# A change to a kernel

A Trainium2 kernel in Tile. Each change is traced through the code before it is run; then its result is given, and at the end why.

## The inputs

From the reference program:

~~~python
D_MODEL = 1024
BATCH = 1
SEQ = 256
DEPTH = 2
DEC_BATCH = 1
DEC_SEQ = 1024
PAST_LEN = 512
GRID_W = 64
HEAD_DIM = 64
N_Q_HEADS = 8
N_KV_HEADS = 2
Q_PER_KV = N_Q_HEADS // N_KV_HEADS
ATTN_W = N_Q_HEADS * HEAD_DIM
KV_W = N_KV_HEADS * HEAD_DIM
Q_BLOCK = 128
ROPE_THETA = 10000.0
ATTN_SCALE = HEAD_DIM ** -0.5
HY_W = 512
HY_SHORT = 3
HY_BANDS = 16
HY_EMB = 2 * HY_BANDS + 1
HY_FH = 64
HY_DECAY_MIN = math.log(100.0) / 1.5
HY_DECAY_MAX = math.log(100.0) / 0.3
LRU_W = 512
LRU_BLOCKS = 8
LRU_BS = LRU_W // LRU_BLOCKS
LRU_CONV = 4
LRU_C = 8.0
D_MIX = ATTN_W + HY_W + LRU_W
PROJ_SIZES = (ATTN_W, KV_W, KV_W, ATTN_W, HY_W, HY_W, HY_W, HY_W, LRU_W, LRU_W)
D_PROJ = sum(PROJ_SIZES)
PROJ_SPLITS = tuple(int(s) for s in np.cumsum(PROJ_SIZES)[:-1])
EPS = 1e-6
F32 = jnp.float32
kernel_name = 'hymba_flow_hybrid_step'
~~~

The reference program's inputs, by name, type and shape:

~~~text
x_prompt: float32 [1, 256, 1024]
x_sample: float32 [1, 1024, 1024]
cache_k: float32 [1, 2, 512, 2, 64]
cache_v: float32 [1, 2, 512, 2, 64]
state_lru: float32 [1, 2, 2, 512]
c: float32 [1, 1024]
c_ctx: float32 [1024]
norm_g: float32 [2, 1024]
w_ada: float32 [2, 1024, 3072]
b_ada: float32 [2, 3072]
w_in: float32 [2, 1024, 4352]
q_norm_g: float32 [2, 64]
k_norm_g: float32 [2, 64]
hy_short_w: float32 [2, 3, 1536]
hy_short_b: float32 [2, 1536]
hy_filt_w1: float32 [2, 33, 64]
hy_filt_b1: float32 [2, 64]
hy_filt_w2: float32 [2, 64, 64]
hy_filt_b2: float32 [2, 64]
hy_filt_w3: float32 [2, 64, 1024]
hy_filt_freq: float32 [2, 2, 64]
hy_filt_decay: float32 [2, 1024]
hy_bias: float32 [2, 512]
lru_conv_w: float32 [2, 4, 512]
lru_conv_b: float32 [2, 512]
lru_wa: float32 [2, 2, 8, 64, 64]
lru_ba: float32 [2, 2, 512]
lru_wx: float32 [2, 2, 8, 64, 64]
lru_bx: float32 [2, 2, 512]
lru_lambda: float32 [2, 2, 512]
w_out: float32 [2, 1536, 1024]
final_g: float32 [1024]
~~~

## The kernel

This version passes the check below. Parts that the changes do not touch are left out, as marked.

~~~python
import math
from contextlib import ExitStack
import numpy as np
import concourse.bass as bass
import concourse.tile as tile
from concourse import mybir
from concourse._compat import with_exitstack
F32 = mybir.dt.float32
F16 = mybir.dt.float16
AF = mybir.ActivationFunctionType
ALU = mybir.AluOpType
AX = mybir.AxisListType
ADD, SUB, MUL, MAX, MIN = ALU.add, ALU.subtract, ALU.mult, ALU.max, ALU.min
P = 128
DEPTH = 2
D = 1024
NL = 1024
NP = 256
T = NL + NP
PAST = 512
NK = PAST + NL + NP
GAP = 1026
W5 = 1288
CH = ((0, 512), (512, 512), (1024, 256))
KT = 8
NMIX = 12
SW = 256.0
SH = 16.0
ISU = 1.0 / (SW * SH)
EPS = 1e-6
MAGIC = 12582912.0
MSC = 16.0
PSH = 8.0 * 12.0 * math.log(2.0)
TWO_PI_HI = 6.28125
TWO_PI_LO = 2.0 * math.pi - 6.28125
# ... lines 36 to 38 left out
TILES = (["k", "v"] + [f"q{h}{g}" for g in range(2) for h in "ab"] + [f"ga{i}" for i in range(4)]
         + [f"hy{n}{i}" for n in "0123" for i in range(4)] + [f"lx{i}" for i in range(4)]
         + [f"gl{i}" for i in range(4)])
TIDX = {n: i for i, n in enumerate(TILES)}
PRM = {}
SPLIT = (("AG", "GV", "AG", "AV", "GG", "AG"), ("VG", "AV", "VG", "VV", "AG", "VV"))
WENG = {"l": "G", "h": "G", "k": "G", "v": "G", "q": "G", "g": "G", "o": "G"}
BUFS = {"h": 8, "f": 4, "a": 8, "y": 8, "by": 6, "ld": 4, "bn": 4, "ba": 2, "wr": 2, "wh": 6, "acc": 2, "s": 2, "o": 2, "m": 2}
R_FS, R_FS1, R_H0, R_H1, R_FM, N_G = 2.0, 3.0, 2.0, 3.0, 1.2, (4, 2)
R_L, R_L3 = 2.2, 1.6
LAST = 2
CE = "V"
XE, SE = "GVVV", "GVG"
QE, BE = "V", "VVVVGGGGGG"
HLO = ((1, 3), (1, 2, 3))
def _prm(name, n):
    PRM[name] = (sum(v[1] for v in PRM.values()), n)
# ... lines 56 to 58 left out
NPRM = sum(v[1] for v in PRM.values())
@with_exitstack
def hybrid_step(ctx, tc, xT, cT, w_ada, w_in, w_out, prm, fpk, w1, w2, w3, decay, ck, cv, wlru,
# ... lines 62 to 64 left out
    cp = ctx.enter_context(tc.tile_pool(name="cp", bufs=1))
    sp = ctx.enter_context(tc.tile_pool(name="sp", bufs=1))
    wp = ctx.enter_context(tc.tile_pool(name="wp", bufs=2))
    sm = ctx.enter_context(tc.tile_pool(name="sm", bufs=2))
    ps = ctx.enter_context(tc.tile_pool(name="ps", bufs=2, space=bass.MemoryType.PSUM))
    dr = ctx.enter_context(tc.tile_pool(name="dr", bufs=1, space=bass.MemoryType.DRAM))
    V, A, G, PE = nc.vector, nc.scalar, nc.gpsimd, nc.tensor
    uid = [0]
    ENG = {"V": V, "G": G}
    def nm(s):
        uid[0] += 1
        return f"{s}_{uid[0]}"
    def S(tag, shape=(P, W5), dt=F32):
        return sp.tile(list(shape), dt, tag=tag, name=nm(tag), bufs=BUFS[tag])
    def Y():
        return S("y", (P, 4, 256))
    def B(tag, shape=(P, 512), dt=F32):
        return S(tag, shape, dt)
    def PS(tag, shape=(P, 512)):
        return ps.tile(list(shape), F32, tag=tag, name=nm(tag), bufs=BUFS[tag])
    def load(dst, src):
        return nc.sync.dma_start(dst, src)
    def stt(out, a, s, b, o0=MUL, o1=ADD, eng=None):
        (eng or V).scalar_tensor_tensor(out, a, s, b, o0, o1)
    def tt(out, a, b, op, eng=None):
        (eng or V).tensor_tensor(out, a, b, op)
    def act(out, a, f, scale=1.0, bias=0.0):
        A.activation(out, a, f, bias=bias, scale=scale)
    def weave(main, *sides):
        have = [0.0] * len(sides)
        for _ in main:
            for i, (g, rate) in enumerate(sides):
                have[i] += rate
                while have[i] >= 1.0:
                    have[i] -= 1.0
                    next(g, None)
    def drain(*gens):
        for g in gens:
            for _ in g:
                pass
    def chain(*gens):
        for g in gens:
            yield from g
    def const(name, shape, src, dt=F32):
        t = cp.tile(list(shape), dt, name=name)
        load(t, src)
        return t
    eps_t = cp.tile([P, 1], F32, name="eps_t")
    V.memset(eps_t, EPS)
    lr_sp = cp.tile([P, DEPTH, 2, 8], F32, name="lr_sp")
    ninv = cp.tile([P, DEPTH, 2, 4], F32, name="ninv")
    Hd = dr.tile([DEPTH, P, 2560], F16, name="Hd")
    modv = cp.tile([P, DEPTH, 24, 2], F32, name="modv")
    sh_t = cp.tile([P, DEPTH, 8, 2], F32, name="sh_t")
    sc_t = cp.tile([P, DEPTH, 8, 2], F32, name="sc_t")
    gt_t = cp.tile([P, DEPTH, 8, 2], F32, name="gt_t")
    fin_t = cp.tile([P, 8], F32, name="fin_t")
    hba = cp.tile([P, DEPTH, 16], F32, name="hba")
    Hl = dr.tile([DEPTH, 2, 8, P, 2, 256], F32, name="Hl")
    Hp = dr.tile([DEPTH, 2, 2, P, 2, 256], F32, name="Hp")
    Xs = dr.tile([KT, P, T], F32, name="Xs")
    Qd = dr.tile([2, 2, 2, P, T], F16, name="Qd")
    Md = dr.tile([8, P, 2, T], F16, name="Md")
    k1 = [cp.tile([P, NK], F16, name=f"k1{g}") for g in range(2)]
    k2 = [cp.tile([P, NK], F16, name=f"k2{g}") for g in range(2)]
    va = [cp.tile([P, NK // P, 2, 65], F16, name=f"va{g}") for g in range(2)]
# ... lines 131 to 134 left out
    def pv(l, name, i=0):
        o, n = PRM[name]
        return pr[:, l, o + i:o + i + 1]
    def pvs(l, name):
        o, n = PRM[name]
        return pr[:, l, o:o + n]
    def small_params():
        V.tensor_scalar(fin_t, pvs(0, "final"), -0.5, None, MUL)
        for l in range(DEPTH):
            o = PRM["qga"][0]
            V.tensor_scalar(pr[:, l, o:o + 3], pr[:, l, o:o + 3], -0.5, None, MUL)
            V.tensor_scalar(hba[:, l, :], pr[:, l, PRM["ba"][0]:PRM["ba"][0] + 16], 0.5, None, MUL)
            e = sm.tile([P, 8], F32, name=nm("e"), tag="e0")
            y = sm.tile([P, 8], F32, name=nm("y"), tag="e1")
            y2 = sm.tile([P, 8], F32, name=nm("y2"), tag="e2")
            z = sm.tile([P, 8], F32, name=nm("z"), tag="e3")
            lam = pvs(l, "lam")
            act(e, lam, AF.Abs)
            act(e, e, AF.Exp, scale=-1.0)
            V.tensor_scalar(y, e, 2.0, None, ADD)
            V.reciprocal(y, y)
            tt(y, y, e, MUL)
            tt(y2, y, y, MUL)
            V.memset(z, 1.0 / 23.0)
            for n in range(21, 0, -2):
                tt(z, z, y2, MUL)
                V.tensor_scalar(z, z, 1.0 / n, None, ADD)
            tt(z, z, y, MUL)
            V.tensor_scalar(y, lam, -1.0, 0.0, MUL, MAX)
            stt(z, z, 2.0, y)
            V.tensor_scalar(lr_sp[:, l, 0], z, -4.0, None, MUL)
            V.tensor_scalar(lr_sp[:, l, 1], z, 4.0, None, MUL)
    def hidden_load():
        w12 = B("ld", (P, 2, P))
        w1_t, w2_t = w12[:33, 0], w12[:, 1]
        load(w1_t, w1)
        load(w2_t, w2)
        ft = [S("a") for _ in range(3)]
        for i, t in enumerate(ft):
            n = min(1024, 2560 - 1024 * i)
            load(t[:33, :n], feats[:, 1024 * i:1024 * i + n])
        return w1_t, w2_t, ft
    def filter_hidden(keep, w1_t, w2_t, ft):
        fbias = sm.tile([P, 8], F32, name="fbias", tag="e0")[:, 0:2]
        tt(fbias, fp[:, 0:2], fp[:, 2:4], MUL)
        ts = [S("h") for _ in range(5)]
        rhs = [ft[c // 2][:33, 512 * (c % 2):512 * (c % 2) + 512] for c in range(5)]
        for st, wt in ((0, w1_t), (1, w2_t)):
            for c, t in enumerate(ts):
                y, k = t[:, :512], t[:, 512:1024]
                p = PS("m")
                PE.matmul(p, wt, rhs[c], start=True, stop=True)
                act(y, p, AF.Identity, scale=fp[:, 2 + st:3 + st], bias=fbias[:, st:st + 1])
                G.tensor_scalar(k, y, 1.0 / (2.0 * math.pi), MAGIC, MUL, ADD)
                G.tensor_scalar(k, k, 1.0, -MAGIC, MUL, ADD)
            for c, t in enumerate(ts):
                y, k = t[:, :512], t[:, 512:1024]
                stt(y, k, -TWO_PI_HI, y)
                stt(y, k, -TWO_PI_LO, y)
                ENG[CE].tensor_scalar(y, y, 3.1415925, -3.1415925, MIN, MAX)
                act(k, y, AF.Sin)
                rhs[c] = k
        for c, t in enumerate(ts):
            hs = B("by" if c < 2 else "ld", (P, 2, 512), F16)
            act(hs[:, 0], rhs[c], AF.Copy, scale=SH)
            stt(hs[:, 1], rhs[c], SH, hs[:, 0], MUL, SUB)
            keep.append(hs)
    def keep_hidden(keep):
        for c, hs in enumerate(keep):
            for l in range(DEPTH):
                load(Hd[l, :, 512 * c:512 * c + 512].rearrange("(x r) c -> r x c", x=2), hs[64 * l:64 * l + 64])
    def butterfly16(u, v, gs):
# ... lines 207 to 231 left out
        s = Y()
        tt(s[:, 0:2], u0[:, 0:2], u1[:, 0:2], ADD, ENG[BE[0]])
        tt(s[:, 2:4], u0[:, 2:4], u1[:, 2:4], ADD, ENG[BE[1]])
        yield
        tt(u0[:, 0:2], u0[:, 0:2], u1[:, 0:2], SUB, ENG[BE[2]])
        tt(u0[:, 2:4], u0[:, 2:4], u1[:, 2:4], SUB, ENG[BE[3]])
        yield
        d, t = u0, u1
        tt(t[:, 0:2], s[:, 0:2], s[:, 2:4], ADD, ENG[BE[4]])
        tt(s[:, 2:4], s[:, 0:2], s[:, 2:4], SUB, ENG[BE[5]])
        yield
        tt(s[:, 0], t[:, 0], t[:, 1], ADD, ENG[BE[6]])
        tt(s[:, 1], t[:, 0], t[:, 1], SUB, ENG[BE[7]])
        gs.update({0: (s[:, 0], s[:, 1]), 4: (s[:, 2], s[:, 3])})
        tt(t[:, 2], d[:, 1], d[:, 3], SUB, ENG[BE[8]])
        tt(t[:, 3], d[:, 1], d[:, 3], ADD, ENG[BE[9]])
        yield
        stt(d[:, 1], t[:, 2], C45, d[:, 0])
# ... lines 250 to 253 left out
    def pairs16(u, v):
        gs, n = {}, 0
        bf = butterfly16(u, v, gs)
        for q in (1, 7, 3, 5, 0, 4, 2, 6):
            while q not in gs or (n < 6 and q in (7, 3, 5)):
                if next(bf, 0) == 0:
                    break
                n += 1
                yield None
                if q in gs:
                    break
            yield q, gs[q]
    def spectrum(g, q, src):
        cn = B("ld", (P, 4, P))
        n = 4 if q == 0 else 3
        load(cn[:, :n], src[q, :, :n])
        m = (0, 1, 2, 3) if q == 0 else (0, 1, 1, 2)
        x = PS("m", (P, 2, 256))
        for o in range(2):
            PE.matmul(x[:, o], cn[:, m[2 * o]], g[0], start=True, stop=False)
            PE.matmul(x[:, o], cn[:, m[2 * o + 1]], g[1], start=False, stop=True)
        return x
    def filter_spectra(l):
        rows = slice(64 * l, 64 * l + 64)
        for hf in range(2):
            wr = B("by", (P, 2, 256))
            for x in range(2):
                load(wr[64 * x:64 * x + 64],
                     w3[rows].rearrange("p (w c) -> p w c", w=2)[:, :, 256 * hf:256 * hf + 256])
            w3_t = B("by", (P, 2, 2, 256), F16)
            act(w3_t[:, 0], wr, AF.Copy, scale=SW)
            stt(w3_t[:, 1], wr, SW, w3_t[:, 0], MUL, SUB)
            dec = B("by", (P, 2, 256))
            load(dec, bass.AP(tensor=decay.tensor, offset=decay.offset + l * 1024 + 256 * hf,
                              ap=[[0, P], [512, 2], [1, 256]]))
            for kind in (1, 0):
                nb = (16, 4)[kind]
                base = (0, 2048)[kind]
                F = [Y() for _ in range(nb // 4)]
                for b4 in range(nb // 4):
                    E = Y()
                    hd = B("ld", (P, 512), F16)
                    load(hd, Hd[l, :, base + 512 * b4:base + 512 * b4 + 512])
                    for j4 in range(4):
                        j = 4 * b4 + j4
                        bw = int(j >= nb // 2)
                        if j4 % 2 == 0:
                            p = PS("m", (P, 2, 256))
                        for x in range(2):
                            PE.matmul(p[:, j4 % 2], hd[:, P * j4:P * j4 + P], w3_t[:, x, bw],
                                      start=(x == 0), stop=(x == 1))
                        act(E[:, j4], dec[:, bw], AF.Exp, scale=ngt[:, 16 * kind + j:16 * kind + j + 1])
                        if j4 % 2 == 1:
                            tt(F[b4][:, j4 - 1:j4 + 1], p, E[:, j4 - 1:j4 + 1], MUL)
                            yield
                    if b4 == nb // 8 and nb == 16:
                        V.memset(F[b4][0:1, 0], 0.0)
                    if nb == 4:
# ... lines 312 to 318 left out
                tt(ac[:, 0], ac[:, 0], ac[:, 1], ADD)
                p = PS("m", (P, 2, 256))
                for i in range(2):
                    PE.matmul(p[:, 0, 2 * i:2 * i + 2], ac[:, 0, P * i:P * i + P], ones[:, :2], start=True, stop=True)
# ... lines 323 to 344 left out
                for step in gs:
# ... lines 346 to 350 left out
                    h = B("by", (P, 2, 256))
                    act(h, x, AF.Copy)
                    load((Hl, Hp)[kind][l, hf, q], h)
                    yield
    def ada(l):
        sc = cp.tile([P, KT, 2], F32, name=f"silu_c{l}") if l == 0 else ada.sc
        if l == 0:
            ada.sc = sc
            th = sm.tile([P, KT, 2], F32, name="th_c")
            act(th, cT_t, AF.Tanh, scale=0.5)
            V.tensor_scalar(th, th, 0.5, 0.5, MUL, ADD)
            tt(sc, th, cT_t, MUL)
        W = 1024 if l == 0 else 512
        for c in range(3072 // W):
            if l == 0:
                p = [PS("s"), PS("s")]
            else:
                p = [PS("acc")]
            for k in range(KT):
                wt = Y().rearrange("p a b -> p (a b)") if l == 0 else B("bn")
                load(wt[:, :W], w_ada[l, k, :, W * c:W * c + W])
                for i, pi in enumerate(p):
                    PE.matmul(pi[:2], sc[:, k], wt[:, 512 * i:512 * i + 512], start=(k == 0), stop=(k == KT - 1))
            for i, pi in enumerate(p):
                row = B("ba" if l == 0 else "bn")
                V.tensor_copy(row[:2, :512], pi[:2])
                pt = PS("o" if l == 0 else "acc")
                for j in range(4):
                    PE.transpose(pt[:, 2 * j:2 * j + 2], row[:2, P * j:P * j + P], ident[:2, :2])
                o = W // P * c + 4 * i
                b = pr[:, l, PRM["b_ada"][0] + o:PRM["b_ada"][0] + o + 4]
                tt(modv[:, l, o:o + 4], pt[:, :8].rearrange("p (a b) -> p a b", b=2),
                   b[:, :, None].to_broadcast([P, 4, 2]), ADD)
            if (c + 1) * W == 2048:
                ada_in(l)
            yield
        V.tensor_scalar(gt_t[:, l], modv[:, l, 16:24], 1.0 / SW, None, MUL)
    def ada_in(l):
        V.tensor_scalar(sh_t[:, l], modv[:, l, 0:8], SH, None, MUL)
        g = pvs(l, "norm_g")
        V.tensor_scalar(sc_t[:, l], modv[:, l, 8:16], 1.0, -0.5 * SH, ADD, MUL)
        tt(sc_t[:, l], sc_t[:, l], g[:, :, None].to_broadcast([P, 8, 2]), MUL)
    def rstd_m2(out, ss, n):
        t = rstd_ln(ss, n)
        act(t, t, AF.Exp, scale=-0.5)
        rstd_newton(out, ss, n, t)
    def rstd_ln(ss, n):
        t = B("bn")[:, :ss.shape[-1]]
        act(t, ss, AF.Ln, scale=1.0 / n, bias=eps_t)
        return t
    def rstd_newton(out, ss, n, t):
        y = B("bn")[:, :ss.shape[-1]]
        V.tensor_scalar(y, ss, 1.0 / n, EPS, MUL, ADD)
        tt(y, y, t, MUL)
        tt(y, y, t, MUL)
        stt(out, y, -3.0, t, ADD, MUL)
    class Squares:
        def __init__(self):
            self.acc = {c0: B("by") for c0, n in CH}
        def at(self, c0, n):
            return self.acc[c0][:, :n]
        def add(self, i, x, c0, n, eng):
            d = self.at(c0, n)
            if i == 0:
                act(d, x, AF.Square)
            else:
                sq = B("bn")[:, :n]
                act(sq, x, AF.Square)
                tt(d, d, sq, ADD, eng)
        def rstd_all(self, chunks):
            p, t = {}, {}
            for c0, n in chunks:
                p[c0] = PS("m")[:, :n]
                PE.matmul(p[c0], ones, self.at(c0, n), start=True, stop=True)
            for c0, n in chunks:
                t[c0] = rstd_ln(p[c0], D)
            for c0, n in chunks:
                act(t[c0], t[c0], AF.Exp, scale=-0.5)
            for c0, n in chunks:
                rstd_newton(self.at(c0, n), p[c0], D, t[c0])
                yield c0, n, self.at(c0, n)
        def rstd(self, c0, n):
            p = PS("m")
            PE.matmul(p[:, :n], ones, self.at(c0, n), start=True, stop=True)
            r = B("bn")
            rstd_m2(r[:, :n], p[:, :n], D)
            return r[:, :n]
    def make_h(l, h, xs, c0, n):
        s = 0 if c0 < NL else 1
        for i in range(KT):
            x = xs[i][:, c0:c0 + n]
            hi, lo = h[i][:, 0, c0:c0 + n], h[i][:, 1, c0:c0 + n]
            if l == 0:
                act(hi, x, AF.Identity, scale=sc_t[:, l, i, s:s + 1], bias=sh_t[:, l, i, s:s + 1])
                V.tensor_scalar(x, x, sc_t[:, l, i, s:s + 1], sh_t[:, l, i, s:s + 1], MUL, ADD)
            else:
                act(hi, x, AF.Copy)
            tt(lo, x, hi, SUB, V if i % 4 in HLO[l] else G)
    def h_tiles():
        return [S("h", (P, 2, W5), F16) for _ in range(KT)]
    def split_w(src, eng):
        raw = wp.tile([P, 512], F32, tag="wr", name=nm("wr"), bufs=BUFS["wr"])
        load(raw, src)
        hi = wp.tile([P, 512], F16, tag="wh", name=nm("wh"), bufs=BUFS["wh"])
        lo = wp.tile([P, 512], F16, tag="wl", name=nm("wl"), bufs=BUFS["wh"])
        if eng == "V":
            act(hi, raw, AF.Copy, scale=SW)
            stt(lo, raw, SW, hi, MUL, SUB)
        else:
            G.tensor_scalar(raw, raw, SW, 0.0, MUL, ADD)
            act(hi, raw, AF.Copy)
            tt(lo, raw, hi, SUB, G)
        return hi, lo
    class Weights:
        def __init__(self):
            self.todo, self.done, self.live = [], {}, []
            for l in range(DEPTH):
                hy = lambda i: [f"hy{n}{i}" for n in (2, 1, 0, 3)]
                names = [f"l{x}{i}" for i in range(4) for x in ("x", "g")]
                names = [n.replace("lg", "gl") for n in names]
                names += hy(0) + hy(1) + ["k", "v", "qa0", "qb0"] + hy(2) + hy(3) + ["qa1", "qb1"]
                names += [f"ga{i}" for i in range(4)] + list(range(KT))
                self.todo += [(l, n) for n in names]
            self.cap = BUFS["wh"]
        def pull(self, need=None):
            while self.todo:
                l, n = self.todo[0]
                size = 3 if isinstance(n, int) else 2
                if need not in self.done and need is not None:
                    pass
                elif sum(x[1] for x in self.live) + size > self.cap:
                    break
                self.todo.pop(0)
                self.live.append(((l, n), size))
                if isinstance(n, int):
                    v = [split_w(w_out[l, n, :, 512 * i:512 * i + 512], WENG["o"]) for i in (1, 2, 0)]
                else:
                    v = [split_w(w_in[l, TIDX[n], :, 512 * i:512 * i + 512], WENG[n[0]]) for i in range(2)]
                self.done[l, n] = v
        def get(self, l, n):
            self.pull((l, n))
            return self.done[l, n]
        def free(self, l, n):
            self.live = [x for x in self.live if x[0] != (l, n)]
            self.pull()
    W = Weights()
    def proj(w, h, c0, n):
        acc = PS("acc")
        for k in range(KT):
            for j, (wi, x) in enumerate(((0, 0), (0, 1), (1, 0))):
                PE.matmul(acc[:, :n], w[k // 4][wi][:, P * (k % 4):P * (k % 4) + P], h[k][:, x, c0:c0 + n],
                          start=(k == 0 and j == 0), stop=(k == KT - 1 and j == 2))
        return acc[:, :n]
    def inproj_steps(l, name, h, evac):
        w = W.get(l, name)
        for c0, n in CH:
            a = proj(w, h, c0, n)
            if c0 == NL:
                W.free(l, name)
            evac(c0, n, a)
            yield
    def raw_chunk(t, acc, n):
        act(t[:, :n], acc, AF.Copy, scale=ISU)
        return t[:, :n]
    def plain(dst):
        return lambda c0, n, a: act(dst[:, c0:c0 + n], a, AF.Copy, scale=ISU)
    def padded(dst):
        G.memset(dst[:, 0:1], 0.0)
        G.memset(dst[:, 1025:1027], 0.0)
        G.memset(dst[:, 1283:1285], 0.0)
        return lambda c0, n, a: act(dst[:, c0 + 1 + 2 * (c0 >= NL):c0 + 1 + 2 * (c0 >= NL) + n], a, AF.Copy, scale=ISU)
    def gated(dst):
        def f(c0, n, a):
            d = dst[:, c0:c0 + n]
            act(d, a, AF.Tanh, scale=0.5 * ISU)
            stt(d, d, 1.0, a, ADD, MUL)
        return f
    GS = 0.5 * ISU
    def conv(u, taps, bias):
        t = S("a")
        for a, b, o in ((0, NL, 0), (NL, T, GAP - NL)):
            act(t[:, a:b], u[:, a + o:b + o], AF.Identity, scale=taps[0], bias=bias)
            for j in range(1, len(taps)):
                stt(t[:, a:b], u[:, a + o + j:b + o + j], taps[j], t[:, a:b])
        return t
    def mix_split(m):
        mx = S("a", (P, 2, W5), F16)
        act(mx[:, 0, :T], m[:, :T], AF.Copy)
        tt(mx[:, 1, :T], m[:, :T], mx[:, 0, :T], SUB, G)
        return mx
    def park(i, m):
        for c0, n in CH:
            t = B("ba", (P, 2, 512), F16)
            act(t[:, 0, :n], m[:, c0:c0 + n], AF.Copy)
            tt(t[:, 1, :n], m[:, c0:c0 + n], t[:, 0, :n], SUB, G)
            load(Md[i, :, :, c0:c0 + n], t[:, :, :n])
    def lru_in(l, i, h, out):
        u, gate = S("f"), S("f")
        out.append((u, gate))
        wu, wg = W.get(l, f"lx{i}"), W.get(l, f"gl{i}")
        eu, eg = padded(u), gated(gate)
        for c0, n in CH:
            a = proj(wu, h, c0, n)
            if c0 == NL:
                W.free(l, f"lx{i}")
            eu(c0, n, a)
            yield
            a = proj(wg, h, c0, n)
            if c0 == NL:
                W.free(l, f"gl{i}")
            eg(c0, n, a)
            yield
    def lru_post(l, i, out):
        u, gate = out[i]
        xc = conv(u, [pv(l, "lw", 4 * i + j) for j in range(4)], pv(l, "lb", i))
        wt = B("ld", (P, 4, P))
        load(wt, wlru[l, i])
        yield
        st = []
        for d in range(2):
            ta, ti = S("a"), S("a")
            for c0, n in CH:
                for z, dst, bo_ in ((0, ta, 4 * d + i), (1, ti, 8 + 4 * d + i)):
                    p = PS("s")
                    PE.matmul(p[:, :n], wt[:, 2 * d + z], xc[:, c0:c0 + n], start=True, stop=True)
                    act(dst[:, c0:c0 + n], p[:, :n], AF.Tanh, scale=0.5, bias=hba[:, l, bo_:bo_ + 1])
                yield
            s_, n_ = lr_sp[:, l, 0, 4 * d + i:4 * d + i + 1], lr_sp[:, l, 1, 4 * d + i:4 * d + i + 1]
            a = S("a")
            act(a[:, :T], ta[:, :T], AF.Exp, scale=s_, bias=s_)
            act(ta[:, :T], ta[:, :T], AF.Tanh, scale=n_, bias=n_)
            a2 = S("a")
            tt(a2[:, :T], a[:, :T], a[:, :T], MUL, G)
            stt(ti[:, :T], ti[:, :T], 1.0, xc[:, :T], ADD, MUL)
            stt(ta[:, :T], a2[:, :T], 1.0, ta[:, :T], ADD, MUL)
            st.append((a, ta, ti))
            yield
        for d, (a, ta, ti) in enumerate(st):
            act(ta[:, :T], ta[:, :T], AF.Sqrt, scale=0.25)
        ys = []
        for d, (a, ta, ti) in enumerate(st):
            tt(ti[:, :T], ti[:, :T], ta[:, :T], MUL)
            h0 = pv(l, "h0", 4 * d + i)
            L, Q = slice(0, NL), slice(NL, T)
            if d:
                L, Q = slice(NL - 1, None, -1), slice(T - 1, NL - 1, -1)
# ... lines 597 to 599 left out
            load(newh[l, d, i], ta[:, e:e + 1])
            ys.append(ta)
            yield
        m = ys[0]
# ... lines 604 to 608 left out
    def hyena_in(l, hf, h, out):
        zs, xg = [], []
        for i in (2 * hf, 2 * hf + 1):
# ... lines 612 to 621 left out
            stt(cs[0][:, :T], cs[0][:, :T], GS, gate[:, :T], MUL, MUL)
            zs.append(cs[1])
            xg.append(cs[0])
        out.append((zs, xg))
    def hyena_post(l, hf, out):
        zs, xg = out[hf]
        zt = [Y() for _ in range(3)]
        for j in range(10):
            if j % 2 == 0:
                p = PS("m", (P, 2, 256))
            for i in range(2):
                PE.transpose(p[:, j % 2, P * i:P * i + P], zs[i][:, P * j:P * j + P], ident)
            if j % 2:
                act(zt[j // 4][:, j % 4 - 1:j % 4 + 1], p, AF.Copy)
                yield
        ys = [S("a") for _ in range(2)]
        pos = {0: 0, 4: 1, 2: 2, 6: 3, 1: 4, 7: 5, 3: 6, 5: 7}
        for kind in (1, 0):
# ... lines 640 to 652 left out
            for step in gs:
# ... lines 654 to 672 left out
                if q == 0:
                    V.tensor_copy(y[0:1], pr1[0:1])
                vp = PS("m", (P, 2, 256))
                for i in range(2):
                    for o in range(2):
                        PE.matmul(vp[:, i], y[:, o, P * i:P * i + P], iv[:, o], start=(o == 0), stop=(o == 1))
                act(vv[pos_k[q] // 2][:, pos_k[q] % 2], vp, AF.Copy)
                yield
            def C(q):
                return vv[pos_k[q] // 2][:, pos_k[q] % 2, :, 0:P]
            def Sn(q):
                return vv[pos_k[q] // 2][:, pos_k[q] % 2, :, P:2 * P]
            def CS(q):
                return vv[pos_k[q] // 2][:, pos_k[q] % 2]
# ... lines 687 to 752 left out
        for i in range(2):
            yield
            ch = 2 * hf + i
            y = ys[i]
            act(y[:, :NL], y[:, :NL], AF.Copy, scale=ninv[:, l, 0, ch:ch + 1])
            act(y[:, NL:T], y[:, NL:T], AF.Copy, scale=ninv[:, l, 1, ch:ch + 1])
            tt(y[:, :T], y[:, :T], xg[i][:, :T], MUL)
            yield
            park(ch, y)
    def ropes(c0, n):
        t = [B("ba") for _ in range(2)]
        for i in range(2):
            load(t[i][:, :n], rope[:, i, c0:c0 + n])
        return t[0][:, :n], t[1][:, :n]
    def head_rstd(srcs, kind, n):
        p = PS("s")
        for i, t in enumerate(srcs):
            sq = B("bn")
            act(sq[:, :n], t, AF.Square)
            PE.matmul(p[:, :n], bo[:, kind], sq[:, :n], start=(i == 0), stop=(i == len(srcs) - 1))
        r = B("bn")
        rstd_m2(r[:, :n], p[:, :n], 64)
        return r[:, :n]
    def kv(l, h):
        wk, wv = W.get(l, "k"), W.get(l, "v")
        def place(kk, c0, n):
            for g in range(2):
                for o in range(2):
                    src = slice(64 * o + 32 * g, 64 * o + 32 * g + 32)
                    load(k1[g][32 * o:32 * o + 32, c0:c0 + n], kk[src, 0, :n])
                    load(k1[g][64 + 32 * o:96 + 32 * o, c0:c0 + n], kk[src, 1, :n])
                    load(k2[g][32 * o:32 * o + 32, c0:c0 + n], kk[src, 0, :n])
        ckt = B("ba")
        load(ckt, ck[l])
        kc = S("f", (P, 2, PAST), F16)
        act(kc[:, 0], ckt, AF.Copy)
        tt(kc[:, 1], ckt, kc[:, 0], SUB, G)
        place(kc, 0, PAST)
        for g in range(2):
            cvt = B("ba", (P, 4, 64))
            load(cvt, cv[l, :, :, g])
            act(va[g][:, 0:4, 0, 0:64], cvt, AF.Copy)
            tt(va[g][:, 0:4, 1, 0:64], cvt, va[g][:, 0:4, 0, 0:64], SUB, G)
        for c0, n in CH:
            raw = S("f", (P, 2, 512))
            kk = S("f", (P, 2, 512), F16)
            x = proj(wk, h, c0, n)
            if c0 == NL:
# ... lines 801 to 805 left out
            if c0 < NL:
                sw = B("bn")
                load(sw[0:64, :n], x[64:128])
                load(sw[64:128, :n], x[0:64])
                cos, sin = ropes(c0, n)
                tt(x, x, cos, MUL)
                stt(sw[:, :n], sw[:, :n], sg, sin, MUL, MUL)
                tt(x, x, sw[:, :n], ADD)
            else:
                load(newk[l], x)
            act(kk[:, 0, :n], x, AF.Copy)
            tt(kk[:, 1, :n], x, kk[:, 0, :n], SUB, G)
            place(kk, PAST + c0, n)
# ... lines 819 to 823 left out
            if c0 >= NL:
                load(newv[l], v)
            p = PS("o", (P, 4, 2, 64))
            m = n // P
            for j in range(m):
                PE.transpose(p[:, j], v[:, P * j:P * j + P], ident)
            s0 = (PAST + c0) // P
            for g in range(2):
                dst = va[g][:, s0:s0 + m]
                act(dst[:, :, 0, 0:64], p[:, :m, g], AF.Copy)
                tt(dst[:, :, 1, 0:64], p[:, :m, g], dst[:, :, 0, 0:64], SUB)
    def queries(l, g, h):
        wa, wb = W.get(l, f"qa{g}"), W.get(l, f"qb{g}")
        for c0, n in CH:
            raw, pq = S("f", (P, 2, 512)), S("f", (P, 2, 2, 512), F16)
            a = proj(wa, h, c0, n)
            if c0 == NL:
# ... lines 841 to 851 left out
            if c0 < NL:
                cos, sin = ropes(c0, n)
                t0, t1 = B("bn")[:, :n], B("bn")[:, :n]
                tt(t0, b, sin, MUL)
                tt(t1, a, sin, MUL, ENG[QE])
                tt(a, a, cos, MUL)
                tt(b, b, cos, MUL)
                tt(a, a, t0, SUB)
                tt(b, b, t1, ADD)
            for o, q in enumerate((a, b)):
                d = pq[:, o]
                act(d[:, 0, :n], q, AF.Copy)
                tt(d[:, 1, :n], q, d[:, 0, :n], SUB, G)
                for x in range(2):
                    load(Qd[g, o, x, :, c0:c0 + n], d[:, x, :n])
    def q_load(pair):
        g = pair // 2
        q1, q2 = S("a", (P, 2, W5), F16), S("a", (P, 2, W5), F16)
        for e in range(2):
            r = 32 * ((2 * pair + e) % 4)
# ... lines 872 to 876 left out
        mxl = sm.tile([P, 16, 3], F32, tag="mxl", name=nm("mxl"))
        m = sm.tile([P, 20], F32, tag="mm", name=nm("mm"))
        return g, q1, q2, mxl, m
    def q_max(st, i):
# ... lines 881 to 883 left out
        if qt < 8:
            for c in range(3):
                p = PS("m")
                PE.matmul(p, lhs, k1[g][:, 512 * c:512 * c + 512], start=True, stop=True)
                V.tensor_reduce(mxl[:, 8 * e + qt, c:c + 1], p, AX.X, MAX)
        else:
            p = PS("m")
            PE.matmul(p[:, :NP], lhs, k1[g][:, PAST + NL:NK], start=True, stop=True)
            o = 16 + 2 * e + qt - 8
            V.tensor_reduce(m[:, o:o + 1], p[:, :NP], AX.X, MAX)
    def q_finish(st):
        g, q1, q2, mxl, m = st
        V.tensor_reduce(m[:, 0:16], mxl, AX.X, MAX)
        p = PS("o")
        PE.transpose(p[:20, :P], m, ident)
        mt = sm.tile([20, P], F16, tag="mt", name=nm("mt"))
        V.tensor_scalar(mt, p[:20, :P], -1.0 / MSC, PSH / MSC, MUL, ADD)
        for e in range(2):
            load(q2[64:65, e, 0:NL], mt[8 * e:8 * e + 8])
            load(q2[64:65, e, NL:T], mt[16 + 2 * e:18 + 2 * e])
    def scores(st, e, c0, last):
# ... lines 905 to 908 left out
        for s2 in range(0, ns, 2):
            p = PS("acc" if s2 % 4 else "s", (P, 2, 256))
            for j in range(2):
                kc = slice(P * (s0 + s2 + j), P * (s0 + s2 + j) + P)
                PE.matmul(p[:, j], k1[g][:, kc], q1[:, e, qs], start=True, stop=False)
                PE.matmul(p[:, j], k2[g][:65, kc], q2[:65, e, qs], start=False, stop=True)
            if s2 % 4 == 0:
                pt = S("y", (P, 2, 4, 256), F16)
                pts.append(pt)
            x = B("by", (P, 2, 256))
            k = s2 % 4
            hi = pt[:, 0, k:k + 2]
            act(x, p, AF.Exp, scale=0.125)
            how = SPLIT[last][s2 // 2]
            if how[0] == "A":
                act(hi, p, AF.Exp, scale=0.125)
            elif how[0] == "V":
                V.tensor_copy(hi, x)
# ... lines 927 to 930 left out
    def values(st, e, c0, pts, ob):
        g = st[0]
        s0, ns = (0, 12) if c0 < NL else (12, 2)
        o = PS("o", (P, 2, 2, 65))
        for qt in range(2):
            for s in range(ns):
# ... lines 937 to 939 left out
        ri = sm.tile([P, 2, 1], F32, tag="ri", name=nm("ri"))
# ... lines 941 to 945 left out
    def emit_out(ob, gate, c0):
        p = PS("o")
        for qt in range(2):
            PE.transpose(p[:, P * qt:P * qt + P], ob[:, qt].rearrange("p a b -> p (a b)"), ident)
        g = gate[:, c0:c0 + 256]
        stt(g, p[:, :256], GS, g, MUL, MUL)
    def first_max(st):
        st[0] = q_load(0)
        for i in range(20):
            q_max(st[0], i)
            yield
        q_finish(st[0])
        yield
    def gate_steps(l, h, gates, which):
        for i in which:
            gates[i] = S("f")
            yield from inproj_steps(l, f"ga{i}", h, gated(gates[i]))
    def attention(l, h, st, gates, fill, every):
        units = [(p, c0, e) for p in range(4) for c0 in range(0, T, 256) for e in range(2)]
        prev, mix = None, []
        for n, (pair, c0, e) in enumerate(units):
            k = n % 10
            if n % every == 0:
                next(fill, None)
            if pair < 3:
                if k == 0:
                    st[pair + 1] = q_load(pair + 1)
                for i in range(2 * k, 2 * k + 2):
                    q_max(st[pair + 1], i)
                if k == 9:
                    q_finish(st[pair + 1])
            pts = scores(st[pair], e, c0, pair == 3)
            if e == 0:
                ob = B("ba", (P, 2, 2, 64))
            if prev is not None:
                values(*prev[0])
                if prev[0][1]:
                    emit_out(prev[0][4], gates[prev[1]], prev[0][2])
                    if prev[0][2] == T - 256:
                        mix.append(mix_split(gates[prev[1]]))
            prev = ((st[pair], e, c0, pts, ob), pair)
        drain(fill)
        values(*prev[0])
        emit_out(prev[0][4], gates[3], prev[0][2])
        mix.append(mix_split(gates[3]))
        return mix
    def outproj(l, mix, xn, sq, rs):
        for ds in [(d,) for d in range(KT - LAST)] + [tuple(range(KT - LAST, KT))]:
            xo = {d: S("f" if d < 4 else "a") for d in ds}
            xn += xo.values()
            for c0, n in CH:
                for d in ds:
                    w = W.get(l, d)
                    xi = B("bn")
                    load(xi[:, :n], (xT if l == 0 else Xs)[d, :, c0:c0 + n])
                    acc = PS("acc")
                    for ki in range(NMIX):
                        k = (ki + 4) % NMIX
                        hi, lo = w[ki // 4]
                        cs = slice(P * (k % 4), P * (k % 4) + P)
                        for j, (wt, x) in enumerate(((hi, 0), (hi, 1), (lo, 0))):
                            PE.matmul(acc[:, :n], wt[:, cs], mix[k][:, x, c0:c0 + n],
                                      start=(ki == 0 and j == 0), stop=(ki == NMIX - 1 and j == 2))
                    if c0 == NL:
                        W.free(l, d)
                    s = 0 if c0 < NL else 1
                    x = xo[d][:, c0:c0 + n]
                    stt(x, acc[:, :n], gt_t[:, l, d, s:s + 1], xi[:, :n])
                    sq.add(d, x, c0, n, V)
                    if l == 0 and len(ds) > 1:
                        load(Xs[d, :, c0:c0 + n], x)
                    elif l == 0 and c0 == NL:
                        load(Xs[d], xo[d][:, :T])
                    yield
                if ds[-1] == KT - 1:
                    rs[c0] = sq.rstd(c0, n)
                    if l + 1 == DEPTH or c0 == 0:
                        through(l, c0, n, xn, rs[c0])
    def through(l, c0, n, xs, r):
        s = 0 if c0 < NL else 1
        for i in range(KT):
            x = xs[i][:, c0:c0 + n]
            if l + 1 < DEPTH:
                stt(x, x, sc_t[:, l + 1, i, s:s + 1], r, MUL, MUL)
                act(x, x, AF.Identity, bias=sh_t[:, l + 1, i, s:s + 1])
            else:
                stt(x, x, fin_t[:, i:i + 1], r, MUL, MUL)
                load(yT[i, :, c0:c0 + n], x)
    fp = const("fp", [P, 4], fpk)
    hid, hin = [], hidden_load()
    xs = [S("f" if i < 4 else "a") for i in range(KT)]
    def x_load(c0, n):
        for i in range(KT):
            load(xs[i][:, c0:c0 + n], xT[i, :, c0:c0 + n])
    def x_norm(chunks):
        for c0, n in chunks:
            for i in range(KT):
                sq.add(i, xs[i][:, c0:c0 + n], c0, n, ENG[SE[c0 // 512]])
        for c0, n, r in sq.rstd_all(chunks):
            for i in range(KT):
                x = xs[i][:, c0:c0 + n]
                tt(x, x, r, MUL, ENG[XE[i % 4]])
    x_load(*CH[0])
    ones = const("ones", [P, P], ones_h)
    cT_t = const("cT", [P, KT, 2], cT)
    pr = const("pr", [P, DEPTH, NPRM], prm)
    ident = const("ident", [P, P], ident_in)
    sq, rs = Squares(), {}
    ada0 = ada(0)
    next(ada0)
    x_norm(CH[:1])
    filter_hidden(hid, *hin)
    next(ada0)
    for c in CH[1:]:
        x_load(*c)
    W.pull()
    h = h_tiles()
    make_h(0, h, xs, *CH[0])
    x_norm(CH[1:])
    for c in CH[1:]:
        make_h(0, h, xs, *c)
    keep_hidden(hid)
    bo = const("bo", [P, 2, P], bones)
    ngt = const("ngt", [P, 20], negt)
    sg = const("sg", [P, 1], sgn)
    small_params()
    for l in range(DEPTH):
        if l:
            h = h_tiles()
            for c0, n in CH:
                if c0:
                    through(l - 1, c0, n, xs, rs[c0])
                make_h(l, h, xs, c0, n)
        out = []
        fs = filter_spectra(0) if l == 0 else iter(())
        weave(lru_in(l, 0, h, out), (fs, R_FS))
        if l == 0:
            drain(ada0)
        for i in range(1, 4):
            weave(lru_in(l, i, h, out), (lru_post(l, i - 1, out), R_L), (fs, R_FS))
        post = lru_post(l, 3, out)
        hout = []
        weave(hyena_in(l, 0, h, hout), (post, R_L3), (fs, R_FS))
        drain(post, fs)
        post = hyena_post(l, 0, hout)
        weave(chain(kv(l, h), queries(l, 0, h), hyena_in(l, 1, h, hout)), (post, R_H0))
        drain(post)
        st, gates = {}, [None] * 4
        post, fm = hyena_post(l, 1, hout), first_max(st)
        weave(chain(queries(l, 1, h), gate_steps(l, h, gates, range(N_G[l]))), (post, R_H1), (fm, R_FM))
        drain(fm, post)
        fill = chain(ada(1) if l == 0 else iter(()), gate_steps(l, h, gates, range(N_G[l], 4)))
        mix = attention(l, h, st, gates, fill, 4 if l == 0 else 3)
        for i in range(8):
            m = S("h", (P, 2, W5), F16)
            load(m[:, :, :T], Md[i])
            mix.append(m)
        xs, sq, rs = [], Squares(), {}
        fs = filter_spectra(1) if l == 0 else iter(())
        weave(outproj(l, mix, xs, sq, rs), (fs, R_FS1))
        drain(fs)
def _dft(Q):
    N, hq = 128 * Q, Q // 2
    p, r, r6 = np.arange(128.0)[:, None], np.arange(128.0)[None, :], np.arange(64.0)[None, :]
    fw, iv = np.zeros((hq, 128, 4, 128)), np.zeros((hq, 128, 2, 256))
    a0, a8 = 2 * np.pi * p * (Q * r6) / N, 2 * np.pi * p * (hq + Q * r6) / N
    alt = np.cos(np.pi * np.arange(128))
    fw[0, :, 0, :64], fw[0, :, 1, 64:] = np.cos(a0), np.cos(a8)
    fw[0, :, 2, :64], fw[0, :, 3, 64:] = -np.sin(a0), -np.sin(a8)
# ... lines 1115 to 1125 left out
def _feats(L):
    f32 = np.float32
    t = np.linspace(0.0, 1.0, L, dtype=f32)
    w = (f32(2.0 * math.pi) * np.arange(L, dtype=f32)) / f32(L)
    f = np.linspace(1e-4, 15, 16, dtype=f32)
    ang = (f[None, :] * w[:, None]).astype(f32).astype(np.float64)
    ft = np.concatenate([t[:, None], np.cos(ang), -np.sin(ang)], 1).astype(f32)
    idx = np.concatenate([np.arange(L), [0], np.arange(L - 1, 0, -1)])
    return ft[idx].T, t[idx]
def _layout(I):
    f32 = np.float32
    a = {k: np.asarray(v) for k, v in I.items()}
    o = {}
    o["xT"] = np.concatenate([a["x_sample"][0], a["x_prompt"][0]], 0).T.reshape(8, 128, T)
    o["cT"] = np.stack([a["c"][0], a["c_ctx"]], -1).reshape(8, 128, 2).transpose(1, 0, 2)
    o["w_ada"] = a["w_ada"].reshape(DEPTH, 8, 128, 3072)
# ... lines 1142 to 1156 left out
    o["w_out"] = w.transpose(0, 3, 2, 1, 4).reshape(DEPTH, 8, 128, NMIX * 128)
    pk = np.zeros((128, DEPTH, NPRM), f32)
    def put(l, name, v):
        s, n = PRM[name]
        pk[:, l, s:s + n] = v
    col = lambda v, n: v.reshape(n, 128).T
    for l in range(DEPTH):
        put(l, "norm_g", col(a["norm_g"][l], 8))
        put(l, "b_ada", col(a["b_ada"][l], 24))
        put(l, "qga", np.tile(a["q_norm_g"][l][0::2], 4)[:, None])
        put(l, "qgb", np.tile(a["q_norm_g"][l][1::2], 4)[:, None])
# ... lines 1168 to 1173 left out
        put(l, "lb", col(a["lru_conv_b"][l], 4))
        put(l, "ba", col(a["lru_ba"][l], 8))
        put(l, "bx", col(a["lru_bx"][l], 8))
        put(l, "lam", col(a["lru_lambda"][l], 8))
        put(l, "h0", col(a["state_lru"][0, l], 8))
        put(l, "final", col(a["final_g"], 8))
    o["prm"] = pk
    o["fpk"] = np.stack([a["hy_filt_b1"].reshape(128), a["hy_filt_b2"].reshape(128),
                         a["hy_filt_freq"][:, 0].reshape(128), a["hy_filt_freq"][:, 1].reshape(128)], 1)
# ... lines 1183 to 1203 left out
    o["feats"] = np.concatenate([fl, fp_], 1)
    o["negt"] = -np.concatenate([tl, tp]).reshape(20, 128).T
    inv = f32(10000.0) ** (-np.arange(16, dtype=f32) / f32(16))
    tok = np.arange(NL)
    ang = np.concatenate([(tok // 64).astype(f32)[None] * inv[:, None], (tok % 64).astype(f32)[None] * inv[:, None]], 0)
    cs = np.stack([np.cos(ang.astype(np.float64)), np.sin(ang.astype(np.float64))], 1).astype(f32)
    o["rope"] = np.tile(cs, (4, 1, 1))
    o["sgn"] = np.repeat([-1.0, 1.0], 64)[:, None].astype(f32)
    o["ones_h"] = np.ones((128, 128), f32)
    g0 = np.arange(128) // 32
    o["bones"] = np.stack([(g0[:, None] == g0[None]), ((g0 % 2)[:, None] == (g0 % 2)[None])], 1).astype(f32)
    o["ident_in"] = np.eye(128, dtype=f32)
    o["fwl"], o["ivl"] = _dft(16)
    o["fwp"], o["ivp"] = _dft(4)
    return o
_ARGS = ["xT", "cT", "w_ada", "w_in", "w_out", "prm", "fpk", "w1", "w2", "w3", "decay", "ck", "cv", "wlru",
         "feats", "negt", "rope", "sgn", "ones_h", "hbias", "bones", "ident_in", "fwl", "fwp", "ivl", "ivp"]
_OUTS = [("yT", (8, 128, T)), ("newk", (DEPTH, 128, NP)), ("newv", (DEPTH, 128, NP)), ("newh", (DEPTH, 2, 4, 128, 1))]
def kernel(**inputs):
# ... lines 1223 to 1227 left out
    for name in _ARGS:
        v = np.ascontiguousarray(lay[name])
        arrays[f"in_{name}"] = v
        args.append(nc.dram_tensor(f"in_{name}", v.shape, mybir.dt.from_np(v.dtype), kind="ExternalInput").ap())
    for name, shape in _OUTS:
        args.append(nc.dram_tensor(f"out_{name}", shape, F32, kind="ExternalOutput").ap())
# ... lines 1234 to 1243 left out
~~~

## The check

Each version is built for the chip and then run in the instruction-level simulator with its race detector on. The run must end, and the outputs must be finite and agree with the reference within bounds. A version can fail by a data race, a semaphore race, a deadlock, NaN or inf, wrong values, a read of memory that it has not written, or a refusal by the build. The simulator fills memory that was never written with NaN and refuses most reads of bytes that still belong to an earlier tile. Tile gives a tile its slot at its first write; tiles of one tag take their slots in the order in which the code first writes them, while other ready work may be reordered; a deadlock over slots is found when the kernel is built. The race detector takes semaphore waits and drains, with what follows from them, as order. Queue order serves between TensorE's matmuls and transposes, except in the row-tile case below; on another engine it does not order a compute instruction's write after an earlier compute instruction's read, whatever the distance. It also counts as data races, when nothing orders them, two engines on one PSUM bank and 32-partition quadrant, reads included; two matmuls from different row tiles of one tiling mode into one bank and quadrant; and two Pool instructions in which different Q7 cores both read or both write the same 16 partitions, the cores being counted from each operand's start partition. A wait on an engine's compute instruction covers its earlier compute instructions. Most reads of SBUF or PSUM bytes last written under another tensor's name are refused, padding included.

## Change 1, to the kernel above

~~~diff
--- before.py
+++ after.py
@@ -419,8 +419,8 @@
                 tt(d, d, sq, ADD, eng)
         def rstd_all(self, chunks):
             p, t = {}, {}
-            for c0, n in chunks:
-                p[c0] = PS("m")[:, :n]
+            for tag, (c0, n) in zip(("m", "m", "acc"), chunks):
+                p[c0] = PS(tag)[:, :n]
                 PE.matmul(p[c0], ones, self.at(c0, n), start=True, stop=True)
             for c0, n in chunks:
                 t[c0] = rstd_ln(p[c0], D)
@@ -435,6 +435,8 @@
             r = B("bn")
             rstd_m2(r[:, :n], p[:, :n], D)
             return r[:, :n]
+    def h_tiles():
+        return [S("h", (P, 2, W5), F16) for _ in range(KT)]
     def make_h(l, h, xs, c0, n):
         s = 0 if c0 < NL else 1
         for i in range(KT):
@@ -446,8 +448,6 @@
             else:
                 act(hi, x, AF.Copy)
             tt(lo, x, hi, SUB, V if i % 4 in HLO[l] else G)
-    def h_tiles():
-        return [S("h", (P, 2, W5), F16) for _ in range(KT)]
     def split_w(src, eng):
         raw = wp.tile([P, 512], F32, tag="wr", name=nm("wr"), bufs=BUFS["wr"])
         load(raw, src)
@@ -544,12 +544,14 @@
             act(t[:, 0, :n], m[:, c0:c0 + n], AF.Copy)
             tt(t[:, 1, :n], m[:, c0:c0 + n], t[:, 0, :n], SUB, G)
             load(Md[i, :, :, c0:c0 + n], t[:, :, :n])
-    def lru_in(l, i, h, out):
+    def lru_in(l, i, h, out, prep=None):
         u, gate = S("f"), S("f")
         out.append((u, gate))
         wu, wg = W.get(l, f"lx{i}"), W.get(l, f"gl{i}")
         eu, eg = padded(u), gated(gate)
         for c0, n in CH:
+            if prep:
+                prep(c0, n)
             a = proj(wu, h, c0, n)
             if c0 == NL:
                 W.free(l, f"lx{i}")
@@ -996,7 +998,7 @@
             for c0, n in CH:
                 for d in ds:
                     w = W.get(l, d)
-                    xi = B("bn")
+                    xi = B("ba")
                     load(xi[:, :n], (xT if l == 0 else Xs)[d, :, c0:c0 + n])
                     acc = PS("acc")
                     for ki in range(NMIX):
@@ -1019,8 +1021,11 @@
                     yield
                 if ds[-1] == KT - 1:
                     rs[c0] = sq.rstd(c0, n)
-                    if l + 1 == DEPTH or c0 == 0:
-                        through(l, c0, n, xn, rs[c0])
+                    if c0 == CH[1][0]:
+                        through(l, *CH[0], xn, rs[0])
+        if l + 1 == DEPTH:
+            for c0, n in CH[1:]:
+                through(l, c0, n, xn, rs[c0])
     def through(l, c0, n, xs, r):
         s = 0 if c0 < NL else 1
         for i in range(KT):
@@ -1029,56 +1034,52 @@
                 stt(x, x, sc_t[:, l + 1, i, s:s + 1], r, MUL, MUL)
                 act(x, x, AF.Identity, bias=sh_t[:, l + 1, i, s:s + 1])
             else:
-                stt(x, x, fin_t[:, i:i + 1], r, MUL, MUL)
+                if c0 == NL and i % 3 == 1:
+                    act(x, x, AF.Copy, scale=fin_t[:, i:i + 1])
+                    tt(x, x, r, MUL, G)
+                else:
+                    stt(x, x, fin_t[:, i:i + 1], r, MUL, MUL)
                 load(yT[i, :, c0:c0 + n], x)
     fp = const("fp", [P, 4], fpk)
     hid, hin = [], hidden_load()
-    xs = [S("f" if i < 4 else "a") for i in range(KT)]
-    def x_load(c0, n):
-        for i in range(KT):
-            load(xs[i][:, c0:c0 + n], xT[i, :, c0:c0 + n])
-    def x_norm(chunks):
-        for c0, n in chunks:
-            for i in range(KT):
-                sq.add(i, xs[i][:, c0:c0 + n], c0, n, ENG[SE[c0 // 512]])
-        for c0, n, r in sq.rstd_all(chunks):
-            for i in range(KT):
-                x = xs[i][:, c0:c0 + n]
-                tt(x, x, r, MUL, ENG[XE[i % 4]])
-    x_load(*CH[0])
+    xs = []
+    for i in range(KT):
+        t = S("f" if i < 4 else "a")
+        load(t[:, :T], xT[i])
+        xs.append(t)
+    ident = const("ident", [P, P], ident_in)
     ones = const("ones", [P, P], ones_h)
+    bo = const("bo", [P, 2, P], bones)
+    pr = const("pr", [P, DEPTH, NPRM], prm)
+    ngt = const("ngt", [P, 20], negt)
     cT_t = const("cT", [P, KT, 2], cT)
-    pr = const("pr", [P, DEPTH, NPRM], prm)
-    ident = const("ident", [P, P], ident_in)
+    sg = const("sg", [P, 1], sgn)
     sq, rs = Squares(), {}
+    for i in range(KT):
+        for c0, n in CH:
+            sq.add(i, xs[i][:, c0:c0 + n], c0, n, ENG[SE[c0 // 512]])
+    filter_hidden(hid, *hin)
     ada0 = ada(0)
     next(ada0)
-    x_norm(CH[:1])
-    filter_hidden(hid, *hin)
+    for c0, n, r in sq.rstd_all(CH):
+        for i in range(KT):
+            x = xs[i][:, c0:c0 + n]
+            tt(x, x, r, MUL, ENG[XE[i % 4]])
     next(ada0)
-    for c in CH[1:]:
-        x_load(*c)
     W.pull()
-    h = h_tiles()
-    make_h(0, h, xs, *CH[0])
-    x_norm(CH[1:])
-    for c in CH[1:]:
-        make_h(0, h, xs, *c)
-    keep_hidden(hid)
-    bo = const("bo", [P, 2, P], bones)
-    ngt = const("ngt", [P, 20], negt)
-    sg = const("sg", [P, 1], sgn)
-    small_params()
     for l in range(DEPTH):
-        if l:
-            h = h_tiles()
-            for c0, n in CH:
-                if c0:
-                    through(l - 1, c0, n, xs, rs[c0])
-                make_h(l, h, xs, c0, n)
+        h = h_tiles()
+        def prep(c0, n):
+            if l and c0:
+                through(l - 1, c0, n, xs, rs[c0])
+            make_h(l, h, xs, c0, n)
+            if l == 0 and c0 == 0:
+                keep_hidden(hid)
+            if l == 0 and c0 == NL:
+                small_params()
         out = []
         fs = filter_spectra(0) if l == 0 else iter(())
-        weave(lru_in(l, 0, h, out), (fs, R_FS))
+        weave(lru_in(l, 0, h, out, prep), (fs, R_FS))
         if l == 0:
             drain(ada0)
         for i in range(1, 4):
~~~

### Trace

1. The hunks in order.
 - `rstd_all`: the PSUM tag per chunk becomes "m", "m", "acc".
 - `h_tiles` moves above `make_h`.
 - `lru_in` gains `prep`, called before each chunk's first `proj`.
 - `outproj`: `xi` moves from tag "bn" to "ba".
 - `outproj`: `through` of chunk 0 is called after chunk 1's rstd. For the last layer, chunks 1 and 2 follow the loop.
 - `through`: in the last layer, for c0 == 1024 and i in 1, 4, 7, the product is split over ScalarE and GpSimd.
 - Start-up: whole-row x loads, constants reordered, all squares first, then `filter_hidden`, `ada0`, `rstd_all(CH)`, `ada0`.
 - Layer loop: `make_h`, `keep_hidden`, `small_params` and the layer-1 `through` calls go into `prep`.

2. `rstd_all` with three chunks. `zip(("m", "m", "acc"), chunks)` gives p[0] and p[512] in "m" (2 banks) and p[1024] in "acc" (2 banks). Does anything else need a third "m" before these release? `filter_hidden`'s ten "m" tiles come earlier, each ended by its `act(y, p, AF.Identity...)`. The following `next(ada0)` uses "s" and "o". The two "m" tiles end at their `rstd_newton` reads. The "bn" writes run t0, t1, t2, y0, y1, y2: three t and one y fill the 4 slots, and y0 ends at `stt(out, y, -3.0, t, ADD, MUL)`, which frees a slot for y1. No cycle.

3. The result goes to `self.at(c0, n)`, also the matmul's rhs. That overwrite follows the matmul through p, which `rstd_ln` reads. The generator yields each chunk and the caller multiplies x by it. Values match the old path: r is about -2 times the reciprocal root, undone by `-0.5 * SH` in `sc_t`.

4. Start-up names. `Squares.add` needs only xs, loaded by `load(t[:, :T], xT[i])`. `filter_hidden` needs `fp`, loaded above. `ada` needs `ident`, `cT_t` and `pr`, all loaded before `next(ada0)`. The second `next(ada0)` has c = 1, (1+1)*1024 == 2048, so `ada_in(0)` writes `sh_t` and `sc_t` before `prep(0, 512)` reads them. Every reader follows its writer.

5. Start-up slots.
 - "a": ft takes 3 and xs 4, so 7 of 8.
 - "f": xs takes 4 of 4.
 - "by": Squares 3 plus two hs, so 5 of 6.
 - "ld": w12 plus three hs, so 4 of 4.
 - "h": five ts, which end at the hs writes; then eight h tiles.
 Between `filter_hidden` and `keep_hidden` nothing takes "ld" or "by": `ada` takes "y" and "ba", `rstd_all` takes "bn", and `pull` takes the wp tags. These fit.

6. Does `lru_in` close a cycle on "f"? The order there is `u, gate = S("f"), S("f")`, then `padded(u)`, whose `G.memset(dst[:, 0:1], 0.0)` is u's first write, and only then `prep(0, 512)`. xs[0..3] hold all four "f" slots until `make_h(l, h, xs, 1024, 256)`, which the code writes later, in the third trip. So that memset is written before the reads that free its slot.
 What does the third `make_h` need? h[i] (own slots, tag "h"), xs[i], `sc_t`, `sh_t`. None depends on u or gate.

7. Following the wait along. Trip 0: proj of wu fills acc 0, whose evacuation waits on u; proj of wg fills acc 1, waiting on gate. Trip 512: `make_h` runs, and its proj waits for an acc slot. Trip 1024: `make_h` reads only finished data. Slots are taken at first write, and tiles of one tag take them in the code's order of first writes; other ready work may move ahead. The ACT, V and G instructions of the two later `make_h` calls use no new slot beyond the already written h tiles, so they can go ahead of the memset and the evacuations. xs[0] then releases, u gets its slot, gate the next, and acc drains. No edge leads from the third `make_h` back to u, so the graph is acyclic. This relies on reordering across the waiting G and ACT work.

8. Layer 1, same place. xs come from `xo`: "f" for d < 4, "a" for 4 to 7. The third `prep` first calls `through(0, 1024, 256, xs, rs[1024])`, needing rs in "bn" and `sc_t[:, 1]`, which `ada(1)` wrote during attention. Again there is no dependence on u. The h tiles need the eight Md tiles released; their last readers are `outproj` matmuls, all earlier. It closes the same way.

9. "bn" across `outproj`. rs[0] now lives through chunk 512. There t, y and r join it: 1 + 3 = 4 of 4. Then `through(l, *CH[0], xn, rs[0])` frees rs[0]. At chunk 1024: rs[512] + t + y + r = 4. `sq` tiles are short, each ended by its add before rstd. With `xi` out of "bn" no further holder appears in printed lines. In the layer-1 `prep` no "bn" is written before `through` reads rs[512] and rs[1024]. The part of `filter_spectra` left out could use "bn"; its printed lines use "by", "y" and "ld".

10. `xi` in "ba": (P, 512) F32 is 2048 bytes, equal to the other "ba" shapes. Attention's last `ob` ends at the final `emit_out`. Two slots rotate over one load and one `stt`.

11. Does moving `through` spoil Xs? For d < 6 `load(Xs[d], xo[d][:, :T])` is written at c0 == 1024 of its own group, before the last group. For d = 6, 7 the store precedes `through` of that chunk. The raw x is saved first in each case, and layer 1 reads Xs only later.

12. `through`'s new pair: `act(x, x, AF.Copy, scale=fin_t[:, i:i + 1])`, the form already used with `ninv`, then `tt(x, x, r, MUL, G)`. Both operands are in SBUF and r is a "bn" tile, so GpSimd touches no PSUM, as the Trainium skill's PSUM page demands. All start at partition 0, so each Q7 core keeps its own partitions. The product x * fin * r is the same.

13. `keep_hidden` now runs in `prep(0, 512)`, before lru_in's first yield. `weave` advances `fs` only after that yield, so Hd is written ahead of `load(hd, Hd[...])`. `ngt` is loaded early. `small_params` runs in the third trip, before any `lru_post` reads `hba` or `lr_sp`, and before `queries` reads qga. The in-place scaling of `pr` touches neither b_ada nor norm_g. `lru_in` still yields six times, so the interleaving with `fs` and `drain(ada0)` is as before.

14. `prep` closes over l, h, xs, rs, late bound. It is called only inside the weave of the same trip, before `xs, sq, rs = [], Squares(), {}`. The last layer's after-loop `through` calls run when `weave` exhausts the generator, so all of yT is written.

15. Weighing. No wrong value or unwritten read appears. The riskiest new access is u's memset queued before the `make_h` that frees its "f" slot; it is closed by `make_h(l, h, xs, c0, n)` depending on nothing in u or gate. The "bn" peak of exactly 4 is next. The forecast is a pass, with a slot deadlock at build as the remaining risk.

Verdict before the run: it passes the check (chance of passing: 82 in 100).

### Result

The version passed the check.

## Why change 1 passed

A near version produced NaN or inf:

~~~text
NonfiniteError: Hd_76 has 65536 nan elements, 100%
~~~

From that version to this one:

~~~diff
--- before.py
+++ after.py
@@ -1074,6 +1074,7 @@
                 through(l - 1, c0, n, xs, rs[c0])
             make_h(l, h, xs, c0, n)
+            if l == 0 and c0 == 0:
+                keep_hidden(hid)
             if l == 0 and c0 == NL:
-                keep_hidden(hid)
                 small_params()
         out = []
~~~

Hd is a DRAM tile written only by `keep_hidden` and read back by `load(hd, Hd[l, :, base + 512 * b4:base + 512 * b4 + 512])` in `filter_spectra`. Change 1 moves the write from before the layer loop into `prep`, while `weave(lru_in(l, 0, h, out, prep), (fs, R_FS))` advances the reader alongside. Tile can order a read after a write only if the write stands earlier in the code's trace.

The line that keeps it right is `if l == 0 and c0 == 0:` above `keep_hidden(hid)`. `lru_in` calls `prep(0, 512)` before its first `yield`, and `weave` calls `next` on `fs` only after a yield. So all of Hd is written first.

In the near version the call stood under `c0 == NL`, the third trip. Each trip yields twice, so four yields came first; with `R_FS` 2.0 that is eight `next` calls on `fs`. The very first reaches the load of `Hd[0, :, 2048:2560]` (kind 1, base 2048) ahead of any write. That read is 128 × 512 = 65536 elements, the count in the message, all NaN because the simulator fills unwritten memory so. That this load is the one reported is likely; the message names only Hd_76. The rule comes from the check's text and the code.

On a chip. No chip run of this version is shown, and a pass in the simulator leaves that open.

The trace in hindsight. The forecast was right, and step 13 gives the deciding reason: `keep_hidden` stands before the first yield, and `fs` advances only after it.

Step 10 is false in "equal to the other "ba" shapes": `ob` is (P, 2, 2, 64) and `cvt` (P, 4, 64) in F32, 1024 bytes per partition; only the largest are 2048. Nothing follows from it.

The pass settles the slot doubts: steps 6 and 7, where u's memset precedes the `make_h` that frees its "f" slot, rested on reordering by the builder; step 9 left open whether left-out lines of `filter_spectra` hold "bn". Step 13's claim that the scaling misses b_ada and norm_g rests on the left-out PRM layout.

To carry over. When a write is moved into a generator that is woven with the generator reading the same DRAM tile, count the yields before the write and the steps the reader takes by then; the write must stand before the reader's first load of the bytes it writes in traced order.
